# A change to a kernel

A Trainium2 kernel in raw Bass. Each change is traced through the code before it is run; then its result is given, and at the end why.

## The inputs

From the reference program:

~~~python
D_MODEL = 1024
BATCH = 1
SEQ = 512
DEPTH = 2
DEC_BATCH = 8
DEC_SEQ = 16
PAST_LEN = 512
CHUNK = 64
QBLOCK = 128
N_A = DEPTH // 2
N_B = DEPTH - N_A
H_A = 4
DK_A = D_MODEL // 2 // H_A
DV_A = D_MODEL // H_A
KD_A = H_A * DK_A
VD_A = H_A * DV_A
GATE_RANK = 16
GATE_TAU = 16.0
IN_A = 2 * KD_A + 2 * VD_A + GATE_RANK
H_B = 8
NOPE = 128
ROPE = 64
V_B = D_MODEL // H_B
VD_B = H_B * V_B
Q_LORA = 384
KV_LORA = 256
IN_B = Q_LORA + VD_B
ROPE_BASE = 10000.0
EPS = 1e-6
kernel_name = "yoco_gla_mla_streaming_step"
_drawn_inputs = setup_inputs
def setup_inputs(seed: int = 0) -> dict:
    key = jax.random.key(seed)
    ks = jax.random.split(key, 24)
    f32 = jnp.float32
    def w(k, shape, fan_in):
        return jax.random.normal(k, shape, f32) * (fan_in ** -0.5)
    def g(k, shape):
        return 1.0 + 0.05 * jax.random.normal(k, shape, f32)
    return {
        "x_prompt": jax.random.normal(ks[0], (BATCH, SEQ, D_MODEL), f32),
        "x_sample": jax.random.normal(ks[1], (DEC_BATCH, DEC_SEQ, D_MODEL), f32),
        "state_gla": jax.random.normal(ks[2], (N_A, DEC_BATCH, H_A, DK_A, DV_A), f32),
        "cache_ckv": jax.random.normal(ks[3], (DEC_BATCH, PAST_LEN, KV_LORA), f32),
        "cache_krope": jax.random.normal(ks[4], (DEC_BATCH, PAST_LEN, ROPE), f32),
        "a_norm_pre": g(ks[5], (N_A, D_MODEL)),
        "a_w_in": w(ks[6], (N_A, D_MODEL, IN_A), D_MODEL),
        "a_w_gate2": w(ks[7], (N_A, GATE_RANK, KD_A), GATE_RANK),
        "a_b_gate": 0.1 * jax.random.normal(ks[8], (N_A, KD_A), f32),
        "a_head_norm": g(ks[9], (N_A, VD_A)),
        "a_w_out": w(ks[10], (N_A, VD_A, D_MODEL), VD_A),
        "a_norm_post": g(ks[11], (N_A, D_MODEL)),
        "kv_norm": g(ks[12], (D_MODEL,)),
        "kv_w_down": w(ks[13], (D_MODEL, KV_LORA + ROPE), D_MODEL),
        "kv_latent_norm": g(ks[14], (KV_LORA,)),
        "kv_w_uk": w(ks[15], (KV_LORA, H_B * NOPE), KV_LORA),
        "kv_w_uv": w(ks[16], (KV_LORA, VD_B), KV_LORA),
        "b_norm_pre": g(ks[17], (N_B, D_MODEL)),
        "b_w_in": w(ks[18], (N_B, D_MODEL, IN_B), D_MODEL),
        "b_q_norm": g(ks[19], (N_B, Q_LORA)),
        "b_w_uq": w(ks[20], (N_B, Q_LORA, H_B * (NOPE + ROPE)), Q_LORA),
        "b_w_out": w(ks[21], (N_B, VD_B, D_MODEL), VD_B),
        "b_norm_post": g(ks[22], (N_B, D_MODEL)),
    }
def setup_inputs(seed=0):
    import zlib
    import numpy as np
    out = dict(_drawn_inputs(seed))
    spreads = {}
    factors = {}
    for name, (base, spread) in spreads.items():
        noise = np.random.default_rng([zlib.crc32(name.encode()), seed]).standard_normal(out[name].shape)
        drawn = base * np.exp(spread * noise) if base else spread * noise
        out[name] = __import__('jax').numpy.asarray(drawn.astype(out[name].dtype))
    for name, factor in factors.items():
        out[name] = (out[name] * factor).astype(out[name].dtype)
    return out
~~~

## The kernel

This version passes the check below. Parts that the changes do not touch are left out, as marked.

~~~python
import concourse.bass as bass
from concourse import mybir
from contextlib import ExitStack
P = 128
D = 1024
KD = D // P
SEQ = 512
SB, SL = 8, 16
PAST = 512
NP = SEQ // P
NT = NP + 1
TOK = NT * P
HALF = TOK // 2
HA, DK, DV = 4, 128, 256
RANK = 16
HB, NOPE, ROPE, VB = 8, 128, 64, 128
RH = ROPE // 2
QL, KL = 384, 256
KQ, KC = QL // P, KL // P
EPS = 1e-6
NEG = -float(2 ** 120)
SCALE = (NOPE + ROPE) ** -0.5
PIECE = 1024
SPLIT = 512
NSTAGE = 4
NWIDE = 8
KEYS = PAST + SL
NKEYS = 3
FIRST_KEY = PAST - KEYS // 2
NBANK = 8
VG = DV + RANK
KRQ = ROPE + QL
WARM = 6
Z_ORDER = (0, HA, 2, 3, 1)
EARLY_GATE = 2
EARLY_TILES = 3
def columns(sizes):
    out, at = {}, 0
    for name, n in sizes:
        out[name] = (at, at + n)
        at += n
    return out, at
CONST, NCONST = columns((("ident", P), ("mask_p", P), ("mask_s", P), ("parity", 2), ("cos", NT * RH), ("sin", NT * RH)))
CONST_R, NCONST_R = columns((("cum_p", P + 2), ("cum_s", P + 2)))
def slabs():
    def halves(w, base, gain):
        return [[(w, k, k + 4, base, 256, gain)] for k in (0, 4)]
    def nope(h):
        return ("b_w_uq", 0, KQ, h * (NOPE + ROPE), NOPE, "b_q_norm"), ("kv_w_uk", 0, KC, h * NOPE, NOPE, None)
    def head(h):
        return *nope(h), ("w_ukT", h, h + 1, 0, KL, None)
    out = {"v0g": [[("v0g", 2 * j, 2 * j + 2, 0, VG, None)] for j in range(KD // 2)]}
    for h in range(HA):
        qk = [[("a_w_in", 0, KD, h * DK, DK, None)], [("a_w_in", 0, KD, (HA + h) * DK, DK, None)]]
# ... lines 55 to 74 left out
SLABS = slabs()
SLAB_NO = {name: n for n, name in enumerate(name for name in SLABS if name != "krq")}
SLAB_AT = {name: n % 2 for name, n in SLAB_NO.items()}
HALF_AT = {name: 0 for name in SLABS}
SLAB_AT["v0g"], SLAB_AT["krq"] = 3, 4
PITCH = {name: {"v0g": 2 * VG, "krq": 2 * KRQ}.get(name, PIECE) for name in SLABS}
# ... lines 81 to 86 left out
def halves_of(name):
    return {(SLAB_AT[name], HALF_AT[name] + i) for i in range(1 if name[0] in ("uvn", "hd") else 2)}
def slabs_before():
    held, out = {}, {}
    for name in SLABS:
        out[name] = list(dict.fromkeys(held[at] for at in sorted(halves_of(name)) if at in held))
        held.update((at, name) for at in halves_of(name))
    return out
BEFORE = slabs_before()
def steps():
    out = []
    def load(name):
        out.extend(("piece", name, j) for j in range(len(SLABS[name])))
    for k in range(KD):
        out += [("xk", k)]
        if k % 2 == 0:
            out += [("piece", "v0g", k // 2)]
        out += [("vx", k)]
    load(("g", 0))
    out += [("xn", t) for t in range(NT)]
    out += [("rq",), ("rr",), ("const",), ("piece", ("qk", 0), 0), ("gf",), ("gfh",), ("gfl",), ("plo", ("qk", 0), 0), ("vg", 0), ("gw",)]
    out += [("vg", 1), ("vg", 2), ("g0", 0), ("g0", 1), ("g0", 2), ("glT",), ("g0x", 0), ("g0x", 1), ("piece", ("qk", 0), 1)]
    out += [("z", u) for u in Z_ORDER] + [("g0x", 2), ("qp", 0), ("plo", ("qk", 0), 1)]
    out += [("ln", 0), ("lg", 0), ("ln", HA), ("lg", HA), ("ln", 2), ("lg", 2), ("lgh", 0), ("lgh", HA), ("ln", 3), ("lg", 3), ("ln", 1), ("lgh", 2), ("lg", 1), ("lgh", 3)]
    out += [("g0", 3), ("lgh", 1), ("g0", 4), ("c", 0), ("em",), ("e", 0), ("q", 0), ("qlo", 0), ("piece", ("qk", 1), 0), ("k", 0), ("klo", 0)]
    out += [("c", 1), ("kT", 0), ("c", 2), ("c", 3)]
    out += [("lds", 0)]
    for h in range(HA):
        last = h + 1 == HA
# ... lines 116 to 119 left out
        out += [("sc", h)]
        if not h:
            out += [("vo",), ("U", h), ("sclo", h), ("Slo", h), ("stp", h), ("piece", ("qk", 1), 1), ("qp", 1)]
        else:
            out += [("U", h), ("sclo", h), ("Slo", h), ("stp", h)] if last else [("sclo", h), ("U", h), ("Slo", h), ("stp", h)]
            out += [("gl", t) for t in range(EARLY_GATE)] if last else []
            load(("wo", "A", 0) if last else ("qk", h + 1))
            out += [] if last else [("gt", h), ("gts", h)]
        if last:
# ... lines 129 to 140 left out
def project_out(out, load, ph):
# ... lines 142 to 156 left out
    for t in range(NT + 4):
# ... lines 158 to 167 left out
        if t > NT:
            out += [("piece", "krq", t - NT - 1)]
        if 0 <= t - 4 < NT:
            out += [("lc", t - 4)]
def latent_layer(out, load):
    out += [("piece", "krq", 3), ("lcn",)]
    out += [("krq", t) for t in range(2)]
    load(("gb", 3))
    out += [("krq", t) for t in range(2, NT)] + [("kr",), ("cn",), ("och",), ("qs",)]
    load(("gb", 2))
    out += [("gb", 3, 0), ("cT", 0), ("cT", 1), ("gb", 3, 1), ("cT", 2), ("cT", 3)]
    load("uqr")
    out += [("gb", 2, 0), ("cT", 4)] + [("qT", t) for t in range(NT)] + [("gb", 2, 1)]
    out += [("qr", 0)]
    load(("gb", 1))
    out += [("qr", 1), ("qr", 2), ("qrT", 0), ("gb", 1, 0), ("qrT", 1), ("qr", 3), ("qrT", 2), ("qr", 4)]
    load(("gb", 0))
    out += [("gb", 1, 1), ("qrT", 3)]
    load(("uvn", 0))
    load(("uvn", 1))
    out += [("gb", 0, 0), ("qrT", 4), ("gb", 0, 1)]
    load(("hd", 0))
    load(("hd", 1))
    out += [("vh", 0, t) for t in range(NP)] + [("vh", 1, 0), ("vh", 1, 1)]
    load(("hd", 2))
    out += [("qn", 0), ("kh", 0), ("vh", 1, 2), ("vh", 1, 3), ("qabs", 0)]
    load(("hd", 3))
    prompt_heads(out, load)
    samples(out, load)
def prompt_heads(out, load):
    for h in range(-1, HB):
        if h >= 0:
            out += [("T", h, 0), ("T", h, 1)]
        if h == HB - 1:
            out += [("Oh", h - 1), ("zr", 1), ("ct", 2), ("ss", 1)]
        else:
            out += [("S", h + 1, 0), ("S", h + 1, 1), ("N", h + 1, 0), ("N", h + 1, 1)]
        if h + 2 < HB:
            out += [("qn", h + 2), ("kh", h + 2)]
        if h == 5:
            out += [("zr", 0), ("cr", 0), ("ot", 0), ("cr", 1), ("ot", 1)]
        if h == 6:
            out += [("cr", 2), ("ot", 2), ("ss", 0)]
        if h >= 0:
            out += [("O", h)] + [("Oh", h)] * (h < 6)
        if h + 2 < HB:
            out += [("qabs", h + 2)] if h != -1 else []
        if h == 0:
            out[out.index(("T", 0, 1)) + 1:out.index(("T", 0, 1)) + 1] = [("qabs", 1)]
        if 0 <= h < 4:
            load(("hd", h + 4))
        if h in (4, 5):
            out += [("ct", h - 4)]
def samples(out, load):
    for b in range(SB):
        out += [("st", b)] + [("zr", b + 2)] * (b + 2 < SB)
        if b + 3 < SB:
            out += [("cr", b + 3), ("ot", b + 3), ("ct", b + 3)]
        if b == 0:
            out += [("Oh", HB - 1)]
        if b + 2 < SB:
            out += [("ss", b + 2)]
        if b > SB - 3:
            out += [("y0", b - SB + 2)]
        if b:
            out += [("cx", b - 1)]
        out += [("sv", b), ("cs", b)]
        if b in (2, 4):
            out += [("piece", ("wo", "B", 0), b // 2 - 1)]
        elif b in (5, 6):
            out += [("piece", "uv", b - 5)]
        elif b == 7:
            load(("wo", "B", 1))
    out += [("ldk",), ("y0", 2), ("cx", SB - 1), ("y0", 3)]
PARTS = {
    "const": ("sp", "pool"), "piece": ("sp", "pool", "act", "dve"), "lds": ("sp",), "sts": ("sp",), "stp": ("sp",), "ldr": ("sp",),
    "och": ("sp",), "y0": ("pe", "act", "dve"), "oy": ("sp",), "keep": ("sp",), "ldk": ("sp",), "yt": ("pe", "act", "dve"), "rz": ("dve",), "oz": ("sp",), "sum": ("pool",), "xk": ("act", "dve"), "xn": ("act",), "vx": ("pe",), "rq": ("pool",), "rr": ("pool",), "plo": ("dve",), "g0x": ("act", "dve"), "gw": ("act", "dve"),
    "gf": ("dve",), "gfh": ("act",), "vo": ("act",), "gfl": ("dve",), "vg": ("act", "dve"), "glT": ("pe", "act"), "g0": ("pe", "act", "dve"), "em": ("act",), "xT": ("pe", "act", "dve"),
    "z": ("pe", "dve", "act"), "ln": ("act",), "lg": ("dve",), "lgh": ("act", "dve"), "qp": ("pe",), "rs": ("act",), "c": ("pe", "act"), "e": ("act",),
    "q": ("dve", "act"), "k": ("pe", "dve", "act"), "qlo": ("dve",), "klo": ("dve",),
    "v": ("pe", "act", "dve"), "vs": ("pe", "act", "dve"), "kT": ("pe", "act", "dve"), "sc": ("pe", "dve", "act"),
    "sclo": ("dve",), "gt": ("pe", "act", "dve"), "gts": ("pe", "act", "dve"), "U": ("pe", "dve", "act"),
    "Slo": ("dve",), "os": ("pe", "act", "pool", "dve"), "o": ("pe", "act", "pool", "dve"), "Us": ("pe", "dve"), "Ux": ("act",),
    "oT": ("pe", "act", "dve"), "y": ("pe", "act", "dve"), "ys": ("pe", "act", "dve"), "r": ("pool", "dve"),
    "rx": ("pool", "dve"), "lc": ("pe", "act", "dve"), "lcn": ("pool", "dve"), "gl": ("pe", "act", "dve"),
    "cn": ("act",), "cT": ("pe", "act", "dve"), "krq": ("pe", "act", "dve"), "kr": ("dve",),
    "qs": ("pool", "act"), "gb": ("pe", "act", "dve"),
    "qT": ("pe", "act", "dve"), "qr": ("pe", "dve"), "qrT": ("pe", "act", "dve"), "qn": ("pe", "act", "dve"),
    "N": ("dve",), "Oh": ("act", "dve"), "cx": ("pe", "act", "dve"), "soh": ("act", "dve"), "kh": ("pe", "act", "dve"), "vh": ("pe", "act", "dve"), "qabs": ("pe", "act", "dve"),
    "S": ("pe", "dve", "act"), "T": ("pe", "act", "dve"), "O": ("pe", "dve"), "ct": ("sp", "act", "dve"),
    "cr": ("sp", "act", "pool"), "ss": ("pe", "dve", "act"), "cs": ("sp",), "ot": ("pool",), "zr": ("pool",),
    "st": ("pe", "act"), "sv": ("pe", "dve"), "so": ("pe", "dve"),
}
def parts(step):
    if step == ("rx", NT - 1):
        return ("pool", "act")
    if step == ("c", 0):
        return ("pe",)
    if step == ("qp", 1):
        return ("pe", "act")
    if step in APART:
        return ("sp", "act")
    if step[0] == "g0" and step[1] < EARLY_TILES:
        return ("pe",)
    if step[0] == "piece" and not any(w[5] for w in SLABS[step[1]][step[2]]):
        return ("sp", "act", "dve")
    return PARTS[step[0]]
LAST_READER = {k: [e for e in p if e in ("act", "dve")][-1] for k, p in PARTS.items() if "pe" in p and len(p) > 1}
LAST_READER.update({k: "dve" for k in ("k", "sc", "U")})
LAST_READER["S"] = LAST_READER["ss"] = "act"
LAST_READER["vg"] = LAST_READER["Us"] = "dve"
STEPS = steps()
assert len(set(STEPS)) == len(STEPS)
STAGED = [s for s in STEPS if s[0] in ("piece", "ct", "cr", "cs")]
STAGED_NO = {s: n for n, s in enumerate(STAGED)}
FIRST_WIDE = STAGED_NO["cr", 2]
def share_stages():
    at, held, mine, old = 0, {}, [], []
    for n in range(len(STAGED)):
        ring = NWIDE if n >= FIRST_WIDE and STAGED[n][0] != "piece" else NSTAGE
        at = min(range(ring), key=lambda i: held.get(i, -1))
        mine.append(at)
        old.append(held.get(at))
        held[at] = n
    return mine, old
STAGE_OF, STAGE_OLD = share_stages()
def next_loads():
    out, at = {}, -1
    for n in range(len(STAGED)):
        if n < NSTAGE or n in FIRST_WEIGHTS or n == NEXT_WEIGHTS:
            continue
        old = STAGE_OLD[n] if STAGE_OLD[n] is not None else FIRST_WIDE - 2
        at = max(at, old)
        out.setdefault(at, []).append(n)
    return {n: out.get(n, []) for n in range(len(STAGED))}
STAGE_NEXT = {}
APART = [("piece", ("qk", 0), j) for j in range(2)]
def low_step(step):
    return ("plo", *step[1:]) if step in APART else step
FIRST_WEIGHTS = [STAGED_NO["piece", ("g", 0), j] for j in range(2)]
NEXT_WEIGHTS = STAGED_NO["piece", ("qk", 0), 0]
STAGE_NEXT.update(next_loads())
assert [s[1:] for s in STAGED if s[0] == "piece"] == [(name, j) for name, pieces in SLABS.items() for j in range(len(pieces))]
def stage_counts():
    count, out = [0] * NWIDE, []
    for n, step in enumerate(STAGED):
        windows = SLABS[step[1]][step[2]] if step[0] == "piece" else [("cache", 0, 1)]
        for w, k0, k1, *_ in windows:
            count[STAGE_OF[n]] += 16 * (k1 - k0 if w == "uq_rope" else 1)
        out.append(count[STAGE_OF[n]])
    return out
STAGE_COUNT = stage_counts()
def count_parts():
    at = {e: {} for e in ("pe", "act", "dve", "pool")}
    for s in STEPS:
        for e in at.keys() & set(parts(s)):
            at[e][s] = len(at[e]) + 1
    return at
AT = count_parts()
def read_out(step):
    if step == ("qp", 1):
        return "act", *step
    if step[0] == "g0" and step[1] < EARLY_TILES:
        return "dve", "g0x", step[1]
    if step[0] in ("qp", "z"):
        return "dve", {"qp": "q", "z": "lg"}[step[0]], *step[1:]
    if step == ("c", 0):
        return "act", "e", 0
    return LAST_READER[step[0]], *step
BANKED = [("vg", i) for i in range(3)] + [s for s in STEPS if "pe" in PARTS[s[0]] and s[0] != "vx"]
ONE_BANK = ("z", "g0", "gl", "vs", "gts", "lc", "qT", "kh", "vh", "qabs", "O", "sv", "cx", "y0", "ys", "yt", "krq", "os", "qr")
FIRST_BANKS = {("vg", 0): (0, 1), ("vg", 1): (2, 3), ("vg", 2): (4,), ("g0", 0): (5,), ("g0", 1): (6,), ("g0", 2): (7,), ("glT",): (0, 1),
               ("z", 0): (0,), ("z", HA): (1,), ("z", 2): (2,), ("z", 3): (3,), ("z", 1): (6,), ("qp", 0): (4, 5), ("g0", 3): (7,), ("g0", 4): (0,),
               ("c", 0): (2, 3), ("k", 0): (6, 7), ("c", 1): (0, 1), ("c", 2): (2, 3), ("kT", 0): (4, 5), ("c", 3): (6, 7)}
def bank_numbers():
    at, held, numbers, earlier = FIRST_BANKS["c", 3][-1] + 1, {}, {}, {}
    for s in BANKED:
# ... lines 345 to 352 left out
        mine = [(at + i) % NBANK for i in range(1 if one else 2)]
        numbers[s], at = mine, at + len(mine)
        earlier[s] = list(dict.fromkeys(held[m] for m in mine if m in held))
        held.update((m, s) for m in mine)
    return numbers, earlier
BANK_NO, BANK_BEFORE = bank_numbers()
USERS = {"v0g": ("vx", KD - 1), "kvc": ("lc", NT - 1), "krq": ("krq", NT - 1), "uqr": ("qr", NT - 1), "uv": ("so",)}
for _h in range(HA):
    USERS["qk", _h] = ("k", _h)
    if _h:
        USERS["v", _h] = ("vs", _h)
    USERS["g", _h] = ("g0", NT - 1) if not _h else ("gts", _h) if _h + 1 < HA else ("gl", NT - 1)
for _ph in "AB":
    for _s in range(4):
# ... lines 367 to 369 left out
for _h in range(HB):
    USERS["hd", _h] = ("qabs", _h)
for _g in range(2):
    USERS["uvn", _g] = ("vh", _g, NP - 1)
STAT = {}
for _name, _n in [(("x",), NT), (("r",), NT), (("rr",), NT), (("rrm",), NT), (("rrh",), NT), (("rh",), NT)] + [(("x1", t), 1) for t in range(NT)] \
        + [(("o", h), NT) for h in range(HA)] + [(("y", ph, t), 4) for ph in "AB" for t in range(NT)] \
        + [(("yr", ph, t), 1) for ph in "AB" for t in range(NT)] + [(("lat",), NT), (("qa",), NT)] \
        + [(("S", h, u), 2) for h in range(HB) for u in range(2)] + [(("ss", b), 2) for b in range(SB)]:
    STAT[_name] = (sum(b - a for a, b in STAT.values()), sum(b - a for a, b in STAT.values()) + _n)
NSTAT = max(b for _, b in STAT.values())
UNITS = ((3, 0), (2, 1))
C_TILES = ((0, 3), (3, 2))
KEY_UNITS = ((0, 3), (1, 2))
def program(nc, dram, outs):
    fp32, fp32r = mybir.dt.float32, mybir.dt.float32r
    ALU, ACT, AX = mybir.AluOpType, mybir.ActivationFunctionType, mybir.AxisListType
    MUL, ADD, SUB = ALU.mult, ALU.add, ALU.subtract
    (y_prompt, y_sample, st_prompt, st_sample, ckv_prompt, krope_prompt, ckv_sample, krope_sample) = outs
    kept = nc.dram_tensor("kept_rows", (P, NT, D), fp32, kind="Internal").ap()
# ... lines 390 to 397 left out
    with ctx:
        def sem(name):
            return ctx.enter_context(nc.semaphore(name))
        place = [-(-nc.sbuf_base // 64) * 64]
        def sb(name, shape, dt=fp32):
            size = 2 if dt == mybir.dt.bfloat16 else 4
            for n in shape[1:]:
                size *= n
            at = place[0]
            place[0] += -(-size // 32) * 32
            assert place[0] <= nc.sbuf_usable_end, (name, place[0], nc.sbuf_usable_end)
            return nc.alloc_sbuf_tensor_at(name, shape, dt, offset=at)
        def pair(name, shape):
            return sb(name + "_hi", shape, fp32r), sb(name + "_lo", shape, fp32r)
        def raw(ap):
            return ap.bitcast(fp32)
        def over(ap, n):
            return ap.unsqueeze(2).to_broadcast([ap.shape[0], ap.shape[1], n])
        def times(ap, n):
            return ap.unsqueeze(1).to_broadcast([ap.shape[0], n, ap.shape[1]])
# ... lines 418 to 533 left out
        def put(at, name, shape, dt=fp32):
            place[0] = at
            return sb(name, shape, dt)
# ... lines 537 to 539 left out
        sT_hi = [put((block_at[4], block_at[4] + 2 * wide, block_at[0])[i], f"sT_hi{i}", [P, KC, KEYS], fp32r) for i in range(NKEYS)]
        sT_lo = [put((block_at[4] + wide, block_at[4] + 3 * wide, block_at[0] + wide)[i], f"sT_lo{i}", [P, KC, KEYS], fp32r) for i in range(NKEYS)]
# ... lines 542 to 555 left out
        pb = [ctx.enter_context(nc.psum_tensor(f"bank{i}", [P, 2, 512], fp32)) for i in range(NBANK // 2)]
        def cst(name, p=P):
            a, b = CONST[name]
            return const[0:p, a:b]
        def cst_r(name, p=P):
            a, b = CONST_R[name]
            return const_r[0:p, a:b]
        ident = cst("ident")
        def rotary_to(t, p):
            return qS[p, :, t * P:(t + 1) * P] if t < NP else qS_s[p, :, :, :].rearrange("p b h n -> p h b n")
        def rotary_from(row, t):
            v = row[0:ROPE, :].rearrange("p (h n) -> p h n", n=P)
            return v if t < NP else v.rearrange("p h (b n) -> p h b n", n=SL)
        next_raw = rows[:, 3, D - TOK:D]
        def first_gate(t):
            return rows[:, t // 3, (t % 3 + 1) * DV:(t % 3 + 2) * DV]
        def first_cum(a, m):
            return banks(("c", 0))[0][:, a, 0:m * (P + 2)].rearrange("p (t n) -> p t n", n=P + 2)
        def late_gate(t):
            return Em[:, t * DV:(t + 1) * DV] if t < EARLY_GATE else th[:, (t - EARLY_GATE) * DV:(t - EARLY_GATE + 1) * DV]
        def latent_to(i, t):
            return cT[i][:, :, t * P:(t + 1) * P] if t < NP else cT_s[i][:, :, :]
        def values_to(g, i, t):
            return vN[:, 4:HB, i, t, :] if g == 0 else vN[:, 0:4, i, t, :]
        def by_stream(x, h):
            return x.rearrange("p k b (h n) -> p k b h n", n=SL)[:, :, :, h, :]
        def S1(name, src=None, t=None):
            a, b = STAT[name]
            src = stat if src is None else src
            return src[:, a:b] if t is None else src[:, a + t:a + t + 1]
# ... lines 586 to 593 left out
        def after(eng, who, *step):
            eng.wait_ge(done[who], AT[who][step])
        def banks(step):
            at = BANK_NO[step]
            b = pb[at[0] // 2][:, at[0] % 2:at[0] % 2 + len(at), :]
            return b, b.rearrange("p a n -> p (a n)")
        def before_bank(eng, step):
            for old in BANK_BEFORE[step]:
                after(eng, *read_out(old))
            return banks(step)
        def weights(name):
            at = HALF_AT[name] * PIECE
            return [x[:, at:] for x in slab[SLAB_AT[name]]]
        def value(h):
            return vN[:, (h + 4) % HB, :, :, :]
        def spot(n, i):
            _kind, name, j = STAGED[n]
            _w, k0, k1, _c0, cols, _g = SLABS[name][j][i]
            if name == "krq":
                wide = sum(w[4] for w in SLABS[name][j])
                at = sum(w[4] for w in SLABS[name][j][:i])
                return stage[STAGE_OF[n]][:, 0:(k1 - k0) * wide].rearrange("p (k n) -> p k n", n=wide)[:, :, at:at + cols]
            at = sum((w[2] - w[1]) * w[4] for w in SLABS[name][j][:i])
            return stage[STAGE_OF[n]][:, at:at + (k1 - k0) * cols].rearrange("p (k n) -> p k n", n=cols)
        def staged_as(kind, step):
            x = stage[STAGE_OF[STAGED_NO[step]]]
            if kind == "cr":
                return x[:, 0:PAST]
            return x[:, :].rearrange("p (k n) -> p k n", n=PAST if kind == "ct" else KL)
        def used(name, j):
            return sum((w[2] - w[1]) * w[4] for w in SLABS[name][j])
        block = ctx.enter_context(nc.Block())
        @block.sync
        def _(sp):
            def load_stage(n):
                step = STAGED[n]
                if STAGE_OLD[n] is None and n >= NSTAGE:
                    after(sp, "pe", "kh", HB - 1)
                    after(sp, "pe", "vh", 1, NP - 1)
                    if STAGE_OF[n] >= NSTAGE + 2:
                        after(sp, "pe", "S", HB - 1, 1)
                        after(sp, "pe", "qabs", HB - 1)
                elif STAGE_OLD[n] is not None and STAGED[STAGE_OLD[n]][0] == "cs":
                    after(sp, "pe", "sv", STAGED[STAGE_OLD[n]][1])
                elif STAGE_OLD[n] is not None:
                    old = STAGED[STAGE_OLD[n]]
                    after(sp, parts(old)[-1] if old not in APART else "dve", *low_step(old))
                if step[0] != "piece":
                    b, m = step[1], PAST if step[0] == "cr" else KC * PAST
                    source = {"ct": "ckvT", "cr": "kropeT", "cs": "cache_ckv"}[step[0]]
                    from_ = dram[source][b]
                    if step[0] == "ct":
                        from_ = from_.rearrange("p k n -> p (k n)")
                    to = stage[STAGE_OF[n]][:, 0:m]
                    if step[0] == "cs":
                        from_, to = from_.rearrange("(s p) n -> p s n", p=P), to.rearrange("p (s n) -> p s n", n=KL)
                    sp.dma_start(to, from_).then_inc(stage_in[STAGE_OF[n]], 16)
                    return
                _kind, name, j = step
                for i, (w, k0, k1, c0, cols, _g) in enumerate(SLABS[name][j]):
                    to = spot(n, i)
                    if w == "uq_rope":
# ... lines 656 to 661 left out
            def load_x(k):
                sp.dma_start(x_raw[:, k, :], dram["xT"][:, k, :]).then_inc(x_in[k], 16)
# ... lines 664 to 681 left out
            for step in STEPS:
                if "sp" not in parts(step):
                    continue
                kind = step[0]
# ... lines 686 to 717 left out
                elif kind == "ldk":
                    after(sp, "pe", "sv", SB - 1)
                    sp.wait_ge(kept_out, 16 * NT)
                    sp.dma_start(xB[:, :, :], kept).then_inc(rest_in, 16)
# ... lines 722 to 745 left out
        def _(pool):
            own = [0]
            def link(ins):
                own[0] += 1
                ins.then_inc(pool_own, 1)
                pool.wait_ge(pool_own, own[0])
            def rms(name, width, count, factor=1.0):
                s, r = S1(name), S1(name, stat2)
                link(pool.tensor_scalar(r, s, 1.0 / width, EPS, MUL, ADD))
                if factor == 1.0:
                    return pool.tensor_tensor(r, r, minus_half[:, 0:count], ALU.pow)
                link(pool.tensor_tensor(r, r, minus_half[:, 0:count], ALU.pow))
                return pool.tensor_scalar(r, r, factor, None, MUL)
# ... lines 759 to 763 left out
            for step in STEPS:
# ... lines 765 to 767 left out
                if kind == "piece":
# ... lines 769 to 774 left out
                    pool.wait_ge(stage_in[STAGE_OF[n]], STAGE_COUNT[n])
                    pool.wait_ge(gains_in, 16 * (len(gain) - 1))
                    for i, (w, k0, k1, c0, cols, g) in enumerate(SLABS[name][j]):
                        if g:
# ... lines 779 to 860 left out
            def copy(out, in_):
                return act.activation(out, in_, ACT.Copy)
# ... lines 863 to 1097 left out
        def _(dve):
            own = [0]
            def link(ins):
                own[0] += 1
                ins.then_inc(dve_own, 1)
                dve.wait_ge(dve_own, own[0])
            def tt(out, a, b, op):
                return dve.tensor_tensor(out, a, b, op)
            def low(lo, full, hi):
                return dve.tensor_tensor(lo, full, raw(hi), SUB)
            def split_parity():
                for own, v in zip(v_own, vv):
                    ins = tt(own[:, :, :], times(raw(v[:, NP, :]), 2), over(cst("parity"), DV), MUL)
                return ins
            def rotate(out, src, tables, scratch):
                cos, sin = tables
                m = src.shape[1]
                t1, t2 = (scratch[:, i * m * RH:(i + 1) * m * RH].rearrange("p (m n) -> p m n", n=RH) for i in range(2))
                a, b = src[:, :, 0:RH], src[:, :, RH:ROPE]
                tt(t1, a, cos, MUL)
                link(tt(t2, b, sin, MUL))
                link(tt(out[:, :, 0:RH], t1, t2, SUB))
                tt(t1, b, cos, MUL)
                link(tt(t2, a, sin, MUL))
                return tt(out[:, :, RH:ROPE], t1, t2, ADD)
            dve.wait_ge(first_gain_in, 16)
            for step in STEPS:
# ... lines 1125 to 1260 left out
                elif kind == "y0":
                    t = step[1]
                    dve.wait_ge(post_in, 48)
                    if t > 1:
                        after(dve, "pool", "ot", SB - 1)
                        after(dve, "pe", "sv", SB - 1)
                    last = tt(y_rows[:, t, 0:256], bank[:, 0, 0:256], post[:, 0:256], MUL)
                elif kind in ("y", "ys"):
# ... lines 1269 to 1301 left out
                elif kind == "cT":
                    t = step[1]
                    c = slice(t * P, (t + 1) * P)
                    low(latent_to(1, t), bank[:, 0, 0:KL].rearrange("p (k n) -> p k n", n=P), latent_to(0, t))
                    low(krL[0:ROPE, c], bank[0:ROPE, 1, 0:P], krS[0:ROPE, c])
                    last = low(krL[ROPE:P, c], bank[0:ROPE, 1, 0:P], krS[0:ROPE, c])
                elif kind == "krq":
                    t = step[1]
# ... lines 1310 to 1313 left out
                elif kind == "qT":
                    t = step[1]
                    c = slice(t * P, (t + 1) * P)
                    last = low(qlT[1][:, :, c], bank[:, 0, 0:QL].rearrange("p (k n) -> p k n", n=P), qlT[0][:, :, c])
                elif kind == "gb":
                    _, s, j = step
# ... lines 1320 to 1331 left out
                    last = rotate(qrn[t % 2][:, :].rearrange("p (h n) -> p h n", n=ROPE), v, tables, rtmp)
                elif kind == "qrT":
                    t = step[1]
                    last = low(rotary_to(t, slice(ROPE, P)), rotary_from(row, t), rotary_to(t, slice(0, ROPE)))
                elif kind == "qn":
                    hi, lo = (x[:, :].rearrange("p (a n) -> p a n", a=2) for x in qN)
                    last = low(lo, bank[:, :, 0:HALF], hi)
                elif kind == "kh":
                    last = low(kN[1][:, :], bank[:, 0, :], kN[0][:, :])
                elif kind == "vh":
                    _, g, t = step
                    last = dve.scalar_tensor_tensor(values_to(g, 1, t), bank[:, 0, :].rearrange("p (h n) -> p h n", n=VB), 0.5, raw(values_to(g, 0, t)), MUL, SUB)
                elif kind == "qabs":
                    hi, lo = (by_stream(x[:, :, :, :], step[1]) for x in qab)
                    last = low(lo, bank[:, 0, 0:KL].rearrange("p (k b n) -> p k b n", k=KC, n=SL), hi)
                elif kind == "ct":
                    b = step[1]
                    last = low(sT_lo[b % NKEYS][:, :, 0:PAST], staged_as("ct", step), sT_hi[b % NKEYS][:, :, 0:PAST])
                elif kind == "S":
                    _, h, u = step
                    i0, i1 = UNITS[u]
                    apart = 512 + (i1 - i0) * P
                    link(dve.memset(row[0:P // 2, i0 * P:i0 * P + 2 * apart].rearrange("p (j n) -> p j n", n=apart)[:, :, P // 2:P], NEG))
                    for j, i in enumerate(UNITS[u]):
                        last = dve.reduce_max(S1(("S", h, u), stat2, j), bank[:, j, 0:(i + 1) * P], AX.X, negate=True)
                elif kind == "T":
                    last = low(pT[step[2]][1][:, :], row[:, 0:TOK], pT[step[2]][0][:, :])
                elif kind == "N":
                    _, h, u = step
                    after(dve, "act", "S", h, u)
                    r = S1(("S", h, u), stat2)
                    link(dve.reciprocal(r, S1(("S", h, u))))
                    for j, (i, c0) in enumerate(zip(UNITS[u], (0, UNITS[u][0] + 1))):
                        v = prob[u][:, c0:c0 + i + 1, :]
                        last = dve.tensor_scalar(v, v, r[:, j:j + 1], None, MUL)
                elif kind == "O":
                    v = gateT[:, step[1], 0:SEQ]
                    last = tt(v, bank[:, 0, :], v, MUL)
                elif kind == "Oh":
                    h = step[1]
                    last = low(oT_lo[:, h, 0:SEQ], gateT[:, h, 0:SEQ], qS[:, h, :])
                elif kind == "ss":
                    b = step[1]
                    last = dve.reduce_max(S1(("ss", b), stat2, 0), row[:, FIRST_KEY:FIRST_KEY + KEYS], AX.X, negate=True)
                elif kind == "sv":
                    b = step[1]
                    after(dve, "act", "ss", b)
                    r = S1(("ss", b), stat2, 1)
                    link(tt(r, S1(("ss", b), t=0), S1(("ss", b), t=1), ADD))
                    link(dve.reciprocal(r, r))
                    last = dve.tensor_scalar(ctxn[:, :], bank[:, 0, 0:KL], r, 0.5, MUL, MUL)
                elif kind == "cx":
                    last = low(qab[1][:, :, step[1], :], bank[:, 0, 0:KL].rearrange("p (k n) -> p k n", n=P), qab[0][:, :, step[1], :])
                elif kind == "so":
                    v = gateT[:, :, SEQ:TOK]
                    last = tt(v, row.rearrange("p (h n) -> p h n", n=P), v, MUL)
                elif kind == "soh":
                    last = low(oT_lo[:, :, SEQ:TOK], gateT[:, :, SEQ:TOK], oS_s[:, :, :])
                last.then_inc(done["dve"], 1)
                dve.wait_ge(done["dve"], AT["dve"][step])
        @block.tensor
        def _(pe):
            def mm3(out, a, b, first, last):
                pe.matmul(out, a[0], b[0], start=first, stop=False)
                pe.matmul(out, a[0], b[1], start=False, stop=False)
                return pe.matmul(out, a[1], b[0], start=False, stop=last)
            def cut(pair_, *idx):
                return tuple(x[idx] for x in pair_)
            A_ = slice(None)
            def natural(row, name, tiles, cols, kts, src):
                w = [x[:, :].rearrange("p (j m) -> p j m", m=PIECE)[:, :, 0:4 * cols].rearrange("p j (k n) -> p j k n", n=cols) for x in weights(name)]
                for i, t in enumerate(tiles):
                    if name[0] == "wo" and name[1] == "A":
                        after(pe, "dve", "oT", t)
                    for k in range(kts):
                        if t == tiles[0] and k % 4 == 0:
                            after(pe, "dve", "piece", name, k // 4)
                        if not src and (t, k) == (NP, 0):
                            after(pe, "dve", "soh")
                        last = mm3(row[:, i * 256:i * 256 + cols], cut(src, A_, k, slice(t * P, (t + 1) * P)) if src else outT(k, t),
                                   cut(w, A_, k // 4, k % 4), k == 0, k == kts - 1)
                return last
            def outT(k, t):
                return qS[:, k, t * P:(t + 1) * P] if t < NP else oS_s[:, k, :], oT_lo[:, k, t * P:(t + 1) * P]
            def ready(name):
                after(pe, "dve", "piece", name, len(SLABS[name]) - 1)
            pe.wait_ge(own_set, 1)
            for _i in range(WARM):
                pe.matmul(pb[2][:, 1, 0:2 * P], q_own[:, 0:SB // 2, :], q_own[:, :, :].rearrange("p b n -> p (b n)"), start=True, stop=True)
            for step in STEPS:
                if "pe" not in parts(step):
                    continue
                kind = step[0]
                bank, row = before_bank(pe, step) if step in BANK_NO else (None, None)
                if kind in ("xT", "oT"):
                    t = step[-1]
                    if kind == "oT":
                        after(pe, "dve", *(("gl", t) if t >= EARLY_GATE else ("o", HA - 1)))
                    else:
                        after(pe, parts(("rx", t))[-1], "rx", t)
                    for k in range(KD):
                        last = pe.transpose(row[:, k * P:(k + 1) * P], rows[:, t, k * P:(k + 1) * P], ident)
                elif kind == "vx":
                    k = step[1]
                    after(pe, "dve", "xk", k)
                    after(pe, "dve", "piece", "v0g", k // 2)
                    w = [x[:, k * VG:(k + 1) * VG] for x in weights("v0g")]
                    for t in range(NT):
# ... lines 1440 to 1470 left out
                elif kind in ("qp", "k"):
                    h = step[1]
                    after(pe, "dve", *low_step(("piece", ("qk", h), 0 if kind == "qp" else 1)))
                    off = 0 if kind == "qp" else PIECE
                    w = [x[:, off:off + KD * DK].rearrange("p (k n) -> p k n", n=DK) for x in weights(("qk", h))]
                    for a in range(2):
                        for k in range(KD):
# ... lines 1478 to 1499 left out
                elif kind == "Us":
                    _, h, j = step
                    after(pe, "dve", *(("vs", h) if h else ("vg", 2)))
                    after(pe, "dve", "kT", h)
                    if not h:
                        pe.wait_ge(done["act"], AT["act"][("vo",)])
                    for n, (x, y) in enumerate(((0, 0), (0, 1), (1, 0))):
# ... lines 1507 to 1548 left out
                elif kind == "krq":
                    t = step[1]
                    w = [x[:, 0:KD * KRQ].rearrange("p (k n) -> p k n", n=KRQ) for x in weights("krq")]
                    for k in range(KD):
                        if t == 0 and k % 2 == 0:
                            after(pe, "dve", "piece", "krq", k // 2)
                        last = mm3(bank[:, 0, 0:KRQ], cut(hat, A_, k, slice(t * P, (t + 1) * P)), cut(w, A_, k), k == 0, k == KD - 1)
                elif kind == "qT":
# ... lines 1557 to 1575 left out
                elif kind == "qrT":
                    t = step[1]
                    after(pe, "dve", "qr", t)
                    for h in range(HB):
                        last = pe.transpose(row[0:ROPE, h * P:(h + 1) * P], qrn[t % 2][:, h * ROPE:(h + 1) * ROPE], ident)
                elif kind == "qn":
                    h = step[1]
                    ready(("hd", h))
                    w = [x[:, 0:KQ * NOPE].rearrange("p (k n) -> p k n", n=NOPE) for x in weights(("hd", h))]
                    for a in range(2):
                        for k in range(KQ):
                            last = mm3(bank[:, a, 0:HALF], cut(w, A_, k), cut(qlT, A_, k, slice(a * HALF, (a + 1) * HALF)), k == 0, k == KQ - 1)
                elif kind == "kh":
                    h = step[1]
                    w = [x[:, KQ * NOPE:(KQ + KC) * NOPE].rearrange("p (k n) -> p k n", n=P) for x in weights(("hd", h))]
                    for c in range(KC):
                        last = mm3(bank[:, 0, :], cut(w, A_, c), cut(cT, A_, c, slice(0, SEQ)), c == 0, c == KC - 1)
                elif kind == "vh":
                    _, g, t = step
                    ready(("uvn", g))
                    after(pe, "dve", "cT", t)
                    w = [x[:, 0:PIECE].rearrange("p (k n) -> p k n", n=4 * VB) for x in weights(("uvn", g))]
                    for c in range(KC):
                        last = mm3(bank[:, 0, :], cut(cT, A_, c, slice(t * P, (t + 1) * P)), cut(w, A_, c), c == 0, c == KC - 1)
                elif kind == "qabs":
                    h = step[1]
                    after(pe, "dve", "qn", h)
                    for c in range(KC):
                        at = (KQ + KC + c) * P
                        last = mm3(bank[:, 0, c * P:(c + 1) * P], cut(weights(("hd", h)), A_, slice(at, at + P)), cut(qN, A_, slice(SEQ, TOK)), True, True)
                elif kind == "S":
                    _, h, u = step
                    after(pe, "dve", "qn", h)
                    after(pe, "dve", "kh", h)
                    after(pe, "dve", "qrT", NT - 1)
                    for j, i in enumerate(UNITS[u]):
# ... lines 1612 to 1617 left out
                    _, h, u = step
                    after(pe, "dve", "N", h, 1)
                    for n, (s, i) in enumerate((s, i) for s in KEY_UNITS[u] for i in range(s, NP)):
                        v = [x for x in range(2) if i in UNITS[x]][0]
                        at = s + (0 if UNITS[v][0] == i else UNITS[v][0] + 1)
                        last = pe.transpose(row[:, n * P:(n + 1) * P], prob[v][:, at, :], ident)
                elif kind == "O":
                    h = step[1]
                    after(pe, "dve", "T", h, 1)
                    after(pe, "dve", "vh", h // 4, NP - 1)
                    for s, u, at in ((s, u, n * (NP - KEY_UNITS[u][0]) * P) for u in range(2) for n, s in enumerate(KEY_UNITS[u])):
                        last = mm3(bank[:, 0, s * P:SEQ], (value(h)[:, 0, s, :], value(h)[:, 1, s, :]),
                                   cut(pT[u], A_, slice(at, at + (NP - s) * P)), s == 0, (u, s) == (1, KEY_UNITS[1][-1]))
                elif kind == "ss":
                    b = step[1]
                    after(pe, "dve", "ct", b)
                    after(pe, "pool", "ot", b)
                    after(pe, "dve", "qabs", HB - 1)
                    q = qS_s[:, b, :, :].rearrange("p h n -> p (h n)")
                    for half in range(2):
                        c0 = half * (KEYS // 2)
                        keys = slice(c0, c0 + KEYS // 2)
                        o = row[:, FIRST_KEY + c0:FIRST_KEY + c0 + KEYS // 2]
                        for c in range(KC):
                            mm3(o, cut(qab, A_, c, b), cut((sT_hi[b % NKEYS], sT_lo[b % NKEYS]), A_, c, keys), c == 0, False)
                        pe.matmul(o, q, skS[b % NKEYS][:, keys], start=False, stop=False)
                        last = pe.matmul(o, q, skL[b % NKEYS][:, keys], start=False, stop=True)
                elif kind == "st":
                    b = step[1]
                    after(pe, "act", "ss", b)
                    for s in range(NT):
                        last = pe.transpose(row[:, s * P:(s + 1) * P], sprob[b % 2][:, s, :], ident)
                elif kind == "sv":
# ... lines 1651 to 1655 left out
                    for s in range(NT):
                        x = staged_as("cs", ("cs", b))[:, s, :] if s < NT - 1 else cn_s[:, :]
                        last = pe.matmul(bank[:, 0, 0:KL], spT[:, s * P:(s + 1) * P], x, start=s == 0, stop=s == NT - 1)
                elif kind == "cx":
# ... lines 1660 to 1662 left out
                elif kind == "so":
                    ready("uv")
                    after(pe, "dve", "cx", SB - 1)
                    w = [x[:, :].rearrange("p (k n) -> p k n", n=HB * VB) for x in weights("uv")]
                    for h in range(HB):
# ... lines 1668 to 1671 left out
_INS = ["x_prompt", "x_sample", "state_gla", "cache_ckv", "cache_krope", "a_norm_pre", "a_w_in", "a_w_gate2", "a_b_gate",
        "a_head_norm", "a_w_out", "a_norm_post", "kv_norm", "kv_w_down", "kv_latent_norm", "kv_w_uk", "kv_w_uv",
        "b_norm_pre", "b_w_in", "b_q_norm", "b_w_uq", "b_w_out", "b_norm_post"]
_GAINS = ["a_norm_pre", "a_head_norm", "kv_norm", "b_norm_pre", "b_q_norm"]
_OUTS = [(1, SEQ, D), (SB, SL, D), (1, 1, HA, DK, DV), (1, SB, HA, DK, DV), (1, SEQ, KL), (1, SEQ, ROPE), (SB, SL, KL), (SB, SL, ROPE)]
def constants():
    import numpy as np
    i = np.arange(P)
    before = (i[:, None] <= i[None, :]).astype(np.float32)
# ... lines 1681 to 1687 left out
    cum_s[:, :P] = before * same * tau
    pos = np.concatenate([np.arange(SEQ), PAST + np.arange(P) % SL]).astype(np.float32)
    inv = np.power(np.float32(10000.0), -np.arange(RH, dtype=np.float32) / np.float32(RH)).astype(np.float32)
    ang = (pos[:, None] * inv[None, :]).reshape(NT, P, RH).transpose(1, 0, 2).reshape(P, NT * RH)
# ... lines 1692 to 1694 left out
def kernel(**inputs):
# ... lines 1696 to 1715 left out
    data["gate3"][64:64 + RANK] = g2
    data["ckvT"] = _np.ascontiguousarray(data["cache_ckv"].reshape(SB, PAST, KC, P).transpose(0, 3, 2, 1))
    data["kropeT"] = _np.ascontiguousarray(_np.tile(data["cache_krope"].transpose(0, 2, 1), (1, 2, 1)))
    data["w_ukT"] = _np.ascontiguousarray(data["kv_w_uk"].reshape(KL, HB, NOPE).transpose(2, 1, 0))
    for name, a in data.items():
        arrays[f"in_{name}_dram"] = a
        dram[name] = nc.dram_tensor(f"in_{name}_dram", a.shape, _mybir.dt.from_np(a.dtype), kind="ExternalInput").ap()
    outs = [nc.dram_tensor(f"out_{i}_dram", shape, _mybir.dt.float32, kind="ExternalOutput").ap() for i, shape in enumerate(_OUTS)]
    program(nc, dram, outs)
    r = _run(nc, [arrays], core_ids=[0])
    return tuple(r.results[0][f"out_{i}_dram"] for i in range(len(_OUTS)))
~~~

## The check

Each version is built for the chip and then run in the instruction-level simulator with its race detector on. The run must end, and the outputs must be finite and agree with the reference within bounds. A version can fail by a data race, a semaphore race, a deadlock, NaN or inf, wrong values, a read of memory that it has not written, or a refusal by the build. The simulator fills memory that was never written with NaN and refuses most reads of bytes that still belong to an earlier tile.

## Change 1, to the kernel above

~~~diff
--- before.py
+++ after.py
@@ -190,43 +190,50 @@
     load(("hd", 1))
     out += [("vh", 0, t) for t in range(NP)] + [("vh", 1, 0), ("vh", 1, 1)]
     load(("hd", 2))
-    out += [("qn", 0), ("kh", 0), ("vh", 1, 2), ("vh", 1, 3), ("qabs", 0)]
-    load(("hd", 3))
+    out += [("qn", 0), ("kh", 0), ("vh", 1, 2)]
     prompt_heads(out, load)
     samples(out, load)
 def prompt_heads(out, load):
     for h in range(-1, HB):
         if h >= 0:
             out += [("T", h, 0), ("T", h, 1)]
-        if h == HB - 1:
-            out += [("Oh", h - 1), ("zr", 1), ("ct", 2), ("ss", 1)]
-        else:
-            out += [("S", h + 1, 0), ("S", h + 1, 1), ("N", h + 1, 0), ("N", h + 1, 1)]
+        if 0 <= h < 4:
+            out += [("piece", ("hd", h + 4), 0)]
+        elif 4 <= h < 6:
+            out += [("ct", h - 4)]
+        if h + 1 < HB:
+            out += [("S", h + 1, 0), ("S", h + 1, 1), ("N", h + 1, 0), ("N", h + 1, 1), ("qabs", h + 1)]
         if h + 2 < HB:
             out += [("qn", h + 2), ("kh", h + 2)]
-        if h == 5:
+        if h == -1:
+            out += [("vh", 1, 3)]
+            load(("hd", 3))
+        elif h == 5:
             out += [("zr", 0), ("cr", 0), ("ot", 0), ("cr", 1), ("ot", 1)]
-        if h == 6:
-            out += [("cr", 2), ("ot", 2), ("ss", 0)]
-        if h >= 0:
-            out += [("O", h)] + [("Oh", h)] * (h < 6)
-        if h + 2 < HB:
-            out += [("qabs", h + 2)] if h != -1 else []
-        if h == 0:
-            out[out.index(("T", 0, 1)) + 1:out.index(("T", 0, 1)) + 1] = [("qabs", 1)]
+        elif h == 6:
+            out += [("cr", 2), ("ss", 0)]
+        if 0 <= h < HB - 1:
+            out += [("O", h), ("Oh", h)]
         if 0 <= h < 4:
-            load(("hd", h + 4))
-        if h in (4, 5):
-            out += [("ct", h - 4)]
+            out += [("plo", ("hd", h + 4), 0)]
+        elif 4 <= h < 6:
+            out += [("cl", h - 4)]
+        elif h == 6:
+            out += [("ot", 2)]
+    out += [("zr", 1), ("ct", 2), ("cl", 2), ("ss", 1)]
 def samples(out, load):
     for b in range(SB):
+        if b == 0:
+            out += [("O", HB - 1)]
         out += [("st", b)] + [("zr", b + 2)] * (b + 2 < SB)
         if b + 3 < SB:
-            out += [("cr", b + 3), ("ot", b + 3), ("ct", b + 3)]
+            out += [("ot", b + 3), ("cr", b + 3), ("ct", b + 3)]
+        if b + 2 < SB:
+            out += [("ss", b + 2)]
+        if b + 3 < SB:
+            out += [("cl", b + 3)]
         if b == 0:
             out += [("Oh", HB - 1)]
-        if b + 2 < SB:
-            out += [("ss", b + 2)]
         if b > SB - 3:
             out += [("y0", b - SB + 2)]
         if b:
@@ -254,7 +261,7 @@
     "qs": ("pool", "act"), "gb": ("pe", "act", "dve"),
     "qT": ("pe", "act", "dve"), "qr": ("pe", "dve"), "qrT": ("pe", "act", "dve"), "qn": ("pe", "act", "dve"),
     "N": ("dve",), "Oh": ("act", "dve"), "cx": ("pe", "act", "dve"), "soh": ("act", "dve"), "kh": ("pe", "act", "dve"), "vh": ("pe", "act", "dve"), "qabs": ("pe", "act", "dve"),
-    "S": ("pe", "dve", "act"), "T": ("pe", "act", "dve"), "O": ("pe", "dve"), "ct": ("sp", "act", "dve"),
+    "S": ("pe", "dve", "act"), "T": ("pe", "act", "dve"), "O": ("pe", "dve"), "ct": ("sp", "act"), "cl": ("dve",),
     "cr": ("sp", "act", "pool"), "ss": ("pe", "dve", "act"), "cs": ("sp",), "ot": ("pool",), "zr": ("pool",),
     "st": ("pe", "act"), "sv": ("pe", "dve"), "so": ("pe", "dve"),
 }
@@ -266,7 +273,7 @@
     if step == ("qp", 1):
         return ("pe", "act")
     if step in APART:
-        return ("sp", "act")
+        return ("sp", "pool", "act") if step[1][0] == "hd" else ("sp", "act")
     if step[0] == "g0" and step[1] < EARLY_TILES:
         return ("pe",)
     if step[0] == "piece" and not any(w[5] for w in SLABS[step[1]][step[2]]):
@@ -301,9 +308,9 @@
         out.setdefault(at, []).append(n)
     return {n: out.get(n, []) for n in range(len(STAGED))}
 STAGE_NEXT = {}
-APART = [("piece", ("qk", 0), j) for j in range(2)]
+APART = [("piece", ("qk", 0), j) for j in range(2)] + [("piece", ("hd", h), 0) for h in range(4, HB)]
 def low_step(step):
-    return ("plo", *step[1:]) if step in APART else step
+    return ("plo", *step[1:]) if step in APART else ("cl", step[1]) if step[0] == "ct" else step
 FIRST_WEIGHTS = [STAGED_NO["piece", ("g", 0), j] for j in range(2)]
 NEXT_WEIGHTS = STAGED_NO["piece", ("qk", 0), 0]
 STAGE_NEXT.update(next_loads())
@@ -637,7 +644,7 @@
                     after(sp, "pe", "sv", STAGED[STAGE_OLD[n]][1])
                 elif STAGE_OLD[n] is not None:
                     old = STAGED[STAGE_OLD[n]]
-                    after(sp, parts(old)[-1] if old not in APART else "dve", *low_step(old))
+                    after(sp, parts(old)[-1] if low_step(old) == old else "dve", *low_step(old))
                 if step[0] != "piece":
                     b, m = step[1], PAST if step[0] == "cr" else KC * PAST
                     source = {"ct": "ckvT", "cr": "kropeT", "cs": "cache_ckv"}[step[0]]
@@ -1344,9 +1351,10 @@
                 elif kind == "qabs":
                     hi, lo = (by_stream(x[:, :, :, :], step[1]) for x in qab)
                     last = low(lo, bank[:, 0, 0:KL].rearrange("p (k b n) -> p k b n", k=KC, n=SL), hi)
-                elif kind == "ct":
+                elif kind == "cl":
                     b = step[1]
-                    last = low(sT_lo[b % NKEYS][:, :, 0:PAST], staged_as("ct", step), sT_hi[b % NKEYS][:, :, 0:PAST])
+                    after(dve, "act", "ct", b)
+                    last = low(sT_lo[b % NKEYS][:, :, 0:PAST], staged_as("ct", ("ct", b)), sT_hi[b % NKEYS][:, :, 0:PAST])
                 elif kind == "S":
                     _, h, u = step
                     i0, i1 = UNITS[u]
@@ -1414,7 +1422,7 @@
             def outT(k, t):
                 return qS[:, k, t * P:(t + 1) * P] if t < NP else oS_s[:, k, :], oT_lo[:, k, t * P:(t + 1) * P]
             def ready(name):
-                after(pe, "dve", "piece", name, len(SLABS[name]) - 1)
+                after(pe, "dve", *low_step(("piece", name, len(SLABS[name]) - 1)))
             pe.wait_ge(own_set, 1)
             for _i in range(WARM):
                 pe.matmul(pb[2][:, 1, 0:2 * P], q_own[:, 0:SB // 2, :], q_own[:, :, :].rearrange("p b n -> p (b n)"), start=True, stop=True)
@@ -1630,7 +1638,7 @@
                                    cut(pT[u], A_, slice(at, at + (NP - s) * P)), s == 0, (u, s) == (1, KEY_UNITS[1][-1]))
                 elif kind == "ss":
                     b = step[1]
-                    after(pe, "dve", "ct", b)
+                    after(pe, "dve", "cl", b)
                     after(pe, "pool", "ot", b)
                     after(pe, "dve", "qabs", HB - 1)
                     q = qS_s[:, b, :, :].rearrange("p h n -> p (h n)")
~~~

### Trace

1. Hunks, in order.
 - `steps` tail and `prompt_heads`: `qabs` h+1 now follows `N` h+1. `vh` 1,3 and the load of `hd` 3 move into h = -1. The `hd` h+4 piece splits into piece and `plo`, and `ct` splits into `ct` and `cl`. `O` 7 moves to `samples`, and `ot` 2 moves after `O` 6.
 - `samples`: `ot` b+3 now precedes `cr` b+3; `ss` b+2 moves ahead of `cl` b+3.
 - `PARTS`: `ct` is sp/act; `cl` is dve. `parts`, `APART` and `low_step` are extended to `hd` 4..7 and `ct`.
 - `load_stage`: the wait for a released stage goes through `low_step`.
 - DVE: the `ct` branch becomes `cl`, with a wait on act `ct`.
 - `ready` goes through `low_step`; PE `ss` waits `cl` instead of `ct`.

2. Can a step be duplicated or missing? `Oh` 0..6 come from `if 0 <= h < HB - 1`, and `Oh` 7 and `O` 7 from b = 0. `qabs` h+1 for h = -1..6 gives 0..7. `cl` 0,1 come at h = 4,5, `cl` 2 after the loop, `cl` 3..7 from b = 0..4. Each appears once, so `assert len(set(STEPS)) == len(STEPS)` holds. The staged pieces keep the order hd 3, 4, ... 7.

3. Does `qn` h+2 overwrite `qN` while `qabs` h+1 still reads it? Formerly `qabs` ran before `S` of the same head; now it runs after `S` and `N` and just before `qn` h+2. Act and DVE write `qN` from the PSUM bank of `qn` h+2, so they follow the completion of those PE matmuls. The Trainium skill's TensorE page states that matmuls complete in program order, so `qabs` h+1 has finished reading by then. First trip: PE runs qabs 0, qn 1; middle: qabs 4, qn 5; last: qabs 6, qn 7. Closed.

4. Are the `hd` slabs free and filled in time? `hd` h+4 is staged in iteration h, and `USERS["hd", _h] = ("qabs", _h)`, with `qabs` h in iteration h-1. So at h = 0 `qabs` 0 is already queued, and at h = 3 `qabs` 3. `hd` 3 still follows `vh` 1,3. `qn` 4 runs at h = 2, after `plo` hd 4 at h = 0, and `ready` names that `plo`. The bodies of DVE `plo` and act `piece` are left out; nothing printed contradicts their use with `hd`.

5. Does SP block in a circle? Stage slots of the 4-ring rotate. The order is hd7, ct0, ct1, cr0, cr1, then cr2, ct2, cr3, ct3 in the new slots 4..7. `FIRST_WIDE - 2` is now `cr` 0 (before: `cr` 1). At that SP step cr2 and ct2 wait `kh` 7, and cr3 and ct3 wait `S` 7,1 and `qabs` 7. `cs` 0 waits `cl` 0; `cr` 4 waits `cl` 1. The data of cr0 and cr1 were requested earlier, at the steps of hd6 and hd7. Nothing on PE up to `qabs` 7 needs a load issued after these, so no cycle forms.

6. Is a stage released too early? For an old `ct`, `low_step` gives `("cl", b)`, differing from old, so SP waits for DVE `cl`. For an old `hd` it waits for `plo`. `cl` itself runs `after(dve, "act", "ct", b)` before the subtraction. Closed.

7. `ct` 2 writes `sT_hi2` at `block_at[0]`. What the `hd` slabs overlap there is not printed, but act has passed `T` 7, whose PE part follows `qabs` 7. The last slab reader is therefore finished whatever the overlap is.

8. What does PE `ss` wait for on the rope keys? It reads `skS[b % NKEYS]` and `skL[b % NKEYS]`. Its waits are `after(pe, "dve", "cl", b)`, `after(pe, "pool", "ot", b)` and `qabs` 7. There is no wait naming `cr`.

9. Who fills those keys? `cr` has parts `("sp", "act", "pool")`. `staged_as("cr", ...)` is the staged PAST columns, and `parts(old)[-1]` makes pool the last reader of that stage. The pool body is left out. The high copy belongs to act and the remainder to pool, since `skL` needs stage minus `skS` and no DVE part exists for `cr`.

10. Which pool steps does the wait on `ot` b cover? Before the change, `[("cr", b + 3), ("ot", b + 3), ("ct", b + 3)]` put pool `cr` ahead of pool `ot`, so AT["pool"][ot b] counted `cr` b as well. Now `[("ot", b + 3), ("cr", b + 3), ("ct", b + 3)]` gives `ot` the lower number. For stream 3, b = 0 queues on pool: zr 2, ot 3, cr 3. At b = 1 it is zr 3, ot 4, cr 4. With pool count N after zr 2, ot 3 is N+1 and cr 3 is N+2. PE `ss` 3 may start at N+1.

11. Is `cr` 3 ordered by another path?
 - `cl` 3 waits act `ct` 3, which follows act `cr` 3. This covers `skS` only: act's own part comes before pool's.
 - SP's load of `cs` 2 takes slot 6 (old `cr` 3) and waits for pool `cr` 3, but its consumer is `sv` 2, in b = 2. `ss` 3 is issued in b = 1, earlier on PE.
 - A pool count reached by `zr` 3 would cover `cr` 3, but `zr` 3 would serve the consumer of `ss` 3's scores, after the matmuls.
 - A bank wait of `ss` 3 concerns an earlier act reader, `st` 0, which does not follow pool `cr` 3 by a printed wait.
 No path closes it.

12. Which streams suffer? `cr` 0, `ot` 0, `cr` 1, `ot` 1 keep the order, and `ot` 2 follows `cr` 2. So `ss` 0..2 are covered. Streams 3..7 are not: the middle one, 5, is queued ot 5, cr 5 at b = 2 and read at b = 3; the last, 7, is queued at b = 4 and read at b = 5. The engines are independent, and being one iteration earlier on pool orders nothing for PE.

13. Remaining: `O` 7 still waits `T` 7,1 and precedes `st` 0. `ss` b+2 ahead of `cl` b+3 concerns a different key slot (b+2 against b+3, modulo 3). `cl` writes `sT_lo[b % NKEYS]` after act `ct`; the act body is left out, and any wait there against `ss` b-3 carries over through act.

14. Weighing: stage release, slabs, `qN` and SP order all close. The swap of `ot` and `cr` leaves the pool write of the low rope keys for streams 3..7 unordered with the PE reads in `ss`, a read-after-write with no semaphore. It holds on every schedule as a missing order, though the values might land in time. The residual doubt is the unprinted pool body of `cr`. The forecast is a data race reported on the rope key tile.

Verdict before the run: it fails with a data race (chance of passing: 25 in 100).

### Result

The version failed with a data race.

~~~text
RaceCondition: Single-core race (core 0)
READ(skL0_160) without proper synchronization with prior op WRITE(skL0_160) which is Pool instruction #136, but this READ is only synchronized with Pool instructions through #135.
Prior Instruction I-825 :  PL TensorTensor wait:S[scalar_done]>=303 out=[dt.float32r@skL0_160_set:[[528, 128], [1, 512]]] in=[dt.float32@stage6_163_set:[[1024, 128], [1, 512]], dt.float32@skS0_157_set:[[528, 128], [1, 512]]] op=AluOpType.subtract  update:S[gpsimd_done]++1
Current Instruction I-8228 :  PE Matmult out=[dt.float32@bank2_set+248:[[1024, 128], [1, 264]]] in=[dt.float32r@skL0_160_set:[[528, 128], [1, 264]], dt.float32r@qS_s_132_set+384:[[1024, 128], [1, 128]]] start_tensor_calc=False stop_tensor_calc=True tile_size=(128, 128) tile_position=(0, 0) 
~~~

## Trying a fix

Step 10 found it. Prior Pool instruction #136, reading `stage6` and `skS0`, is pool `cr` 3; the current Matmult on `skL0` is `ss` 3, synchronized only through #135, `ot` 3. A wait on pool `cr` covers streams 3..7 and, through `sv` 7, `y0`, while keeping the swapped order.

~~~diff
--- before.py
+++ after.py
@@ -1641,4 +1641,5 @@
                     after(pe, "dve", "cl", b)
                     after(pe, "pool", "ot", b)
+                    after(pe, "pool", "cr", b)
                     after(pe, "dve", "qabs", HB - 1)
                     q = qS_s[:, b, :, :].rearrange("p h n -> p (h n)")
~~~

Both pool steps of a stream now precede its score matmuls, whichever was queued first. Pool `cr` b directly follows `ot` b for streams 3..7, and PE already depends on act `ct` b, which follows act `cr` b, so a circle is unlikely. `y0` stays covered because `sv` 7 follows `ss` 7. No count or space changes. The left-out act and pool bodies could still hide a second ordering fault, which is the main doubt. Chance of passing: 84 in 100.

The patched version passed the check.

The run confirms that a pool wait on `cr` b removes the reported race, and the simulator found no second fault; the patched version was not run on a chip. This cures the fault: PE waits for the write that it reads. The swapped order stays, so no part of the change is given up. The older wait on `ot` b is still needed for streams 0 to 2, where `ot` follows `cr`. No other printed place needs mending.

## Why change 1 failed

The rule that decides the case is in the code: a wait on an engine's count covers its steps only up to that count. The Trainium skill's overview says that engines run in parallel and synchronize only through semaphores, so a chip could read stale low keys of stream 0 in stream 3. Before the change `cr` b came ahead of `ot` b on pool, and the one wait on `ot` covered both.

The trace in hindsight. The forecast before the run was right, and steps 10 and 11 decided it. Two steps slip, without weight for the verdict. Step 1 says `steps` tail, but the first hunk lies in `latent_layer`. Step 6 says that for an old `hd` SP waits for `plo`: that holds for `hd` 4 to 7, which are in `APART`, while for `hd` 0 to 3 SP waits for the DVE part of the piece itself. Step 9 inferred the left-out pool body of `cr`, and the message settles it. Step 11's remarks on what `zr` 3 serves and on which steps held the banks of `ss` 3, and step 13's on the act body, rested on left-out lines; the first result confirms that no path covered `cr` 3. The trace named no second fault, and the patched version passed with the same swap.

To carry over. When two steps of one engine are swapped, list every wait in other engines that names either one: a wait on a count covers only the steps numbered up to it, and may have covered a neighbour's write merely by order.
